# A change to a kernel

A Trainium2 kernel in raw Bass. Each change is traced through the code before it is run; then its result is given, and at the end why.

## The inputs

From the reference program:

~~~python
D_MODEL = 1024
BATCH = 1
SEQ = 256
DEPTH = 2
N_MIXERS = 2
N_RWKV_LAYERS = (DEPTH + 1) // 2
N_DSA_LAYERS = DEPTH // 2
N_META = 16
D_FF = 2816
NORM_EPS = 1e-6
HEAD_DIM = 64
ROPE_DIM = HEAD_DIM // 4
ROPE_THETA = 500000.0
RWKV_HEADS = D_MODEL // HEAD_DIM
D_DECAY_LORA = 64
D_AAA_LORA = 64
D_GATE_LORA = 160
RWKV_LN_EPS = 64e-5
ATT_HEADS = D_MODEL // HEAD_DIM
ATT_KV_HEADS = 4
ATT_GROUP = ATT_HEADS // ATT_KV_HEADS
IDX_HEADS = 8
IDX_DIM = 64
TOPK_MAX = 256
Q_BLOCK = 128
ATT_Q_W = ATT_HEADS * HEAD_DIM
ATT_KV_W = ATT_KV_HEADS * HEAD_DIM
IDX_Q_W = IDX_HEADS * IDX_DIM
ATT_SPLITS = (ATT_Q_W, ATT_Q_W + ATT_KV_W, ATT_Q_W + 2 * ATT_KV_W,
              ATT_Q_W + 2 * ATT_KV_W + IDX_Q_W, ATT_Q_W + 2 * ATT_KV_W + IDX_Q_W + IDX_DIM)
ATT_IN_W = ATT_Q_W + 2 * ATT_KV_W + IDX_Q_W + IDX_DIM + IDX_HEADS
DEPTH_2 = 1
RET_HEADS = 4
RET_DV = D_MODEL // RET_HEADS
RET_DK = RET_DV // 2
RET_CHUNK = 128
SC_WIDTH = D_MODEL
CONV_WIDTH = 3
NSA_DH = 64
WINDOW = 512
def setup_inputs(seed=0):
    out = dict(first_inputs(seed))
    for name, value in second_inputs(seed + 1).items():
        if name != "x":
            out[name + "_2"] = value
    return out
def setup_inputs(seed=0):
    import zlib
    import numpy as np
    out = dict(_drawn_inputs(seed))
    spreads = {}
    factors = {'rk_w1': 2.879,
     'rk_w2': 3.019,
     'rk_k_k': 2.696,
     'at_q_g': 8.0,
     'at_k_g': 8.0,
     'attn_norm_w_2': 3.171,
     'ret_norm_w_2': 39.097,
     'nsa_cmp_pos_2': 200.0,
     'ffn_norm_w_2': 15.925,
     'final_norm_w_2': 20.354,
     'nsa_cmp_w1_2': 3.472,
     'nsa_cmp_w2_2': 3.124}
    for name, (base, spread) in spreads.items():
        noise = np.random.default_rng([zlib.crc32(name.encode()), seed]).standard_normal(out[name].shape)
        drawn = base * np.exp(spread * noise) if base else spread * noise
        out[name] = __import__('jax').numpy.asarray(drawn.astype(out[name].dtype))
    for name, factor in factors.items():
        out[name] = (out[name] * factor).astype(out[name].dtype)
    return out
~~~

## The kernel

This version passes the check below. Parts that the changes do not touch are left out, as marked.

~~~python
from contextlib import ExitStack
import numpy as np
import concourse.bass as bass
from concourse import mybir
ALU = mybir.AluOpType
ACT = mybir.ActivationFunctionType
F32 = mybir.dt.float32
F32R = mybir.dt.float32r
AX_X = mybir.AxisListType.X
P = 128
D = 1024
DT = D // P
SEQ = 256
N_META = 16
T = SEQ + N_META
CHUNKS = [(0, N_META), (N_META, P), (N_META + P, P)]
# ... lines 17 to 26 left out
HALF_ROWS = 64
# ... lines 28 to 90 left out
for _n, _s in (("ident", (P,)), ("ones", (P,)), ("eps", (4,)), ("head_ones", (P,)), ("rope_swap", (P,)), ("ret_swap", (P,)),
               ("level", (LEVELS - 1, HALF_ROWS)), ("level_0t", (HALF_ROWS,)), ("eye", (HALF_ROWS,)), ("tri", (2, P)), ("reset", (T,)), ("cos", (T,)), ("sin", (T,)),
# ... lines 93 to 99 left out
def constants():
    c = {n: np.zeros((P,) + s, np.float32) for n, (_, s) in CONSTS.items()}
    r = np.arange(P)
    c["ident"][:] = np.eye(P)
# ... lines 104 to 110 left out
    for n in range(LEVELS - 1):
        m = 1 << n
        t, s = r[:, None] % HALF_ROWS, r[None, :HALF_ROWS]
        c["level"][:, n] = (t // (2 * m) == s // (2 * m)) & (t // m % 2 == 1) & (s // m % 2 == 0)
    c["level_0t"][:] = np.tile(c["level"][:HALF_ROWS, 0].T, (2, 1))
    c["eye"][:] = np.tile(np.eye(HALF_ROWS), (2, 1))
# ... lines 117 to 119 left out
    for t0, _ in CHUNKS:
# ... lines 121 to 130 left out
    for n, (t0, size) in enumerate(CHUNKS):
# ... lines 132 to 147 left out
def build(nc, stream, x_in, params, consts, decay, out):
    with ExitStack() as ctx:
# ... lines 150 to 153 left out
        S = Semaphores()
# ... lines 155 to 195 left out
        ps = ctx.enter_context(nc.psum_tensor("ps", [P, 8, 512], F32))
        def const(name):
            at, shape = CONSTS[name]
            v = con[:, at:at + int(np.prod(shape))]
            return v.rearrange("p (a b) -> p a b", a=shape[0]) if len(shape) == 2 else v
        def param(name, n=0):
            at = PARAMS[name][0] + 8 * n
            return par[:, at:at + 8]
        def column(name, n=0):
            at = PARAMS[name][0] + n
            return par[:, at:at + 1]
        def eps(n):
            at = CONSTS["eps"][0] + n
            return con[:, at:at + 1]
        def carve(owner, *shapes):
            at, views = 0, []
            for shape in shapes:
                n = int(np.prod(shape))
                v = owner[:, at:at + n]
                if len(shape) == 2:
                    v = v.rearrange("p (a b) -> p a b", a=shape[0])
                if len(shape) == 3:
                    v = v.rearrange("p (a b c) -> p a b c", a=shape[0], b=shape[1])
                if len(shape) == 4:
                    v = v.rearrange("p (a b c d) -> p a b c d", a=shape[0], b=shape[1], c=shape[2])
                views.append(v)
                at += n
            assert at <= owner.shape[1], at
            return views
        ident, ones, head_ones = const("ident"), const("ones"), const("head_ones")
# ... lines 226 to 232 stand in the diff
        DECAY = float(np.exp(-0.5))
        in_parts = nc.alloc_sbuf_tensor_at("in_parts", [P, 2 * DT * T], F32, offset=alone - 2 * DT * T * 4)
        r_high = nc.alloc_sbuf_tensor_at("r_high", [P, DT, T], F32R, offset=alone + 48 * T * 4)
        r_low = nc.alloc_sbuf_tensor_at("r_low", [P, DT, T], F32R, offset=alone + 16 * T * 4)
        mixed = in_parts[:, DT * T:2 * DT * T].rearrange("p (a t) -> p a t", a=DT)
        def flat(v):
            return v.rearrange("p a t -> p (a t)")
        y_split = [nc.alloc_sbuf_tensor_at(name, [P, DT, T], F32R, offset=alone + at * T * 4)
                   for name, at in (("time_mix_high", 72), ("time_mix_low", 64))]
        sizes = [C for _, C in CHUNKS]
        even = carve(group, *[(6, P)] * 3, *[(4, 2, C) for C in sizes] * 2,
                     *[(4, B) for B in RK_SIDE] * 2, *[(4, HALF_ROWS)] * 4, (6, P))
        beside_levels = carve(in_parts, *[(4, B) for B in RK_SIDE] * 2, (2, T), (2, T), (4, HD), (4, HD), *[(4, 2, N_META)] * 2,
                              *[(4, HALF_ROWS)] * 4)
        odd = [carve(flat(v), *shapes) for v, shapes in (
            (T1[:, :, :], [(4, 2, P)] * 2), (T2[:, :, :], [(4, 2, P)] * 2), (A[:, 24:32, :], [(6, P)] * 2))]
        rk_tm = (even[0:3], [even[19], *odd[2]])
        rk_lb = (even[3:6], [beside_levels[10], odd[0][0], odd[1][0]])
        rk_lk = (even[6:9], [beside_levels[11], odd[0][1], odd[1][1]])
        rk_xt, rk_x, rk_ym = (even[9:12], beside_levels[3:6]), even[12:15], beside_levels[0:3]
        rk_square, rk_root, rk_z, rk_sa = beside_levels[6:10]
        rk_upper = [[None, *v] for v in (even[15:17], beside_levels[12:14])]
        rk_lower = [[None, *v] for v in (even[17:19], beside_levels[14:16])]
        rk_mid, rk_mid_exp, rk_end, rk_ends, states = carve(small, (3, 8), (3, 8), (3, 8), (2, 8, 2), (4, 2, HD))
        rk_s = states.rearrange("p (c u) a v -> p c u a v", c=2)
        rk_lora = rms
        (rk_head_rows,) = carve(group[:, 2 * SPLIT_RING * HALF * P:], (DT, 2, HD))
        at_flat = A[:, :, :].rearrange("p a t -> p (a t)")
# ... lines 261 to 280 left out
        DSA_STEPS = [(4 * n + g, g, n, CHUNKS[n + 1][0], CHUNKS[n + 1][0] + P,
                      [(k0, KC, at_vtm[0:KC, kc, g, :, :].rearrange("p a v -> p (a v)")) for kc, (k0, KC) in enumerate(CHUNKS[:n + 2])])
                     for n in range(2) for g in range(4)]
        NSA_STEPS = []
        for g in range(4):
            for c in range(2):
                keys = (c + 1) * P
                for branch in (1, 2, 0):
                    if branch:
                        k, bias = ns_k[:, 4 * branch - 4 + g, 0:keys], const("neg")[:, 1 + c, N_META:N_META + keys]
                        parts = [(kc * P, P, ns_vtm[kc][:, branch - 1, g, :, :].rearrange("p a v -> p (a v)"))
                                 for kc in range(c + 1)]
                    else:
                        k, bias = ns_cmp_k[:, g * N_CMP:(g + 1) * N_CMP], const("neg_cmp")[:, c, :]
# ... lines 295 to 307 left out
        def rk_level_bank(c, i):
            C, B = CHUNKS[c][1], RK_SIDE[c]
            bank, at = ((4, 64 * i), (max(i - 1, 0), 0), (2 + max(i - 1, 0), 0))[c]
            return ps[0:C, bank, at:at + 4 * B].rearrange("p (q t) -> p q t", q=4)
# ... lines 312 to 315 left out
        def masked(g, c, i):
            return MASKS.index((g, c, i)) + 1
# ... lines 318 to 322 left out
        for name, kt, nt in PLAN:
# ... lines 324 to 326 left out
            for i in range(nt):
                if name == "ffn":
                    by = "act" if i % 2 == 0 else "dve"
                elif name == "ffn2" or (name == "sc_in" and i >= 16):
# ... lines 331 to 397 left out
        def _(pe):
# ... lines 399 to 408 left out
            def out_tile(bank, pos, rhs, kt, turn=None, size=T, before_k=None):
                for k in range(kt):
# ... lines 411 to 416 left out
                    elif used_pending[0]:
# ... lines 418 to 459 left out
            def linear_by_two(name, rhs):
                s = stage_number(name)
                _, kt, nt = PLAN[s]
                for i in range(nt):
                    tile = tiles_before[s] + i
                    bank_free(tile)
                    for k in range(kt):
# ... lines 467 to 470 left out
                        elif used_pending[0]:
# ... lines 472 to 492 left out
            def feed_forward(f, size=T, tokens=slice(0, T)):
# ... lines 494 to 499 left out
                def pair(turn, p):
                    for half in range(2):
                        if conv:
                            value, step, name = d + 2 * (p - 2) + half + 1, 2 * RING, "dve_emptied"
                        elif half == 0:
# ... lines 505 to 547 left out
            def rk_turn(g, c):
                t0, C = CHUNKS[c]
                now = slice(t0, t0 + C)
                before = 3 * g + c
                if g:
                    pe.wait_ge(S["rk_masked"], 2 * before)
                if c == 0:
                    pe.wait_ge(S["rk_prepared"], g + 1)
                settle(C)
                for i, first in enumerate((32, 8, 16)):
                    for u in range(2):
                        n = 2 * i + u
                        mm = pe.transpose(ps[0:C, rk_banks(g, c) + n // 4, n % 4 * P:(n % 4 + 1) * P],
                                          A[:, first + 2 * g + u, now], ident)
                mm.then_inc(S["rk_turned"], 1)
            def rk_score(g, c, i):
                t0, C = CHUNKS[c]
                now = slice(t0, t0 + C)
                before = 3 * g + c
                if i == 0:
                    pe.wait_ge(S["rk_tm_copied"], before + 1)
                else:
                    pe.wait_ge(S["rk_masked"], masked(g, c, 0))
                settle(C)
                for q, par, u, p in rk_heads:
                    tile = 2 * g + u
                    o = ps[0:C, rk_banks(g, c) + par, u * 256:(u + 1) * 256].rearrange("p (a t) -> p a t", a=2)[:, :, 0:C]
                    mm = pe.matmul(o, A[p:p + HD, (32, 8)[i] + tile, now], AL[p:p + HD, 8 + tile:33 + tile:24, now],
                                   start=True, stop=True)
# ... lines 577 to 588 stand in the diff
                    if n == LEVELS - 1:
# ... lines 590 to 601 stand in the diff
                for q in range(4):
                    if n == LEVELS - 1:
                        mm = pe.matmul(ot[TOP, q, :], y[BOTTOM, q, :], rk_lower[g % 2][c][BOTTOM, q, :],
                                       start=True, stop=True)
                        continue
                    for b in RK_BLOCKS[c] if n < nl - 1 else ():
                        if n < LEVELS - 2 or b == TOP:
                            pe.matmul(o[b, q, :], xt[b, q, :], y[b, q, :], start=True, stop=True)
                    for b in RK_BLOCKS[c]:
                        mm = pe.matmul(ot[b, q, :], y[b, q, :], xt[b, q, :], start=True, stop=True)
                mm.then_inc(S[f"rk_merge{c}_ready"], 1)
            def rk_levels(g):
                for n in range(LEVELS):
                    chunks = [c for c in RK_ORDER if n < RK_LEVELS[c]]
                    for c in chunks:
                        rk_under(g, c, n)
                        yield
                    for c in chunks if n else ():
                        rk_merge(g, c, n)
                        yield
            def rk_chain_banks(g):
                return (7, 6) if g == 3 else (5, 5)
            def rk_right(g, c):
                t0, C = CHUNKS[c]
                if c:
                    pe.wait_ge(S["rk_state_ready"], g * 2 + c)
                if (g or c) and (g < 3 or c == 0):
                    pe.wait_ge(S["rk_y_copied"], 3 * g + c)
                if c == 0 and g:
# ... lines 631 to 640 left out
            def rk_solve(g, c):
                C = CHUNKS[c][1]
                pe.wait_ge(S["rk_z_copied"], 3 * g + c + 1)
                pe.wait_ge(S[f"rk_x{c}_added"], (g + 1) * RK_COUNT[c])
                settle(C)
                for q in range(4):
                    o = ps[0:C, 5, q * HD:(q + 1) * HD]
                    if c:
                        pe.matmul(o[TOP, :], rk_upper[g % 2][c][:, q, :], rk_z[:, q, :], start=True, stop=True)
                        mm = pe.matmul(o[BOTTOM, :], rk_lower[g % 2][c][:, q, :], rk_z[:, q, :], start=True, stop=True)
                    else:
                        mm = pe.matmul(o, rk_xt[g % 2][c][0:C, q, :], rk_z[0:C, q, :], start=True, stop=True)
                mm.then_inc(S["rk_sa_ready"], 1)
            def rk_update(g, c):
                C = CHUNKS[c][1]
# ... lines 656 to 666 left out
            def rk_output(g, c):
                t0, C = CHUNKS[c]
                now = slice(t0, t0 + C)
                tm, lb, lk = rk_tm[g % 2][c], rk_lb[g % 2][c], rk_lk[g % 2][c]
# ... lines 671 to 677 left out
                for u in range(2):
                    pair = [(2 * par + u, par, HD * par, ps[HD * par:HD * (par + 1), rk_chain_banks(g)[1], u * P:u * P + C])
                            for par in range(2)]
                    for q, par, p, o in pair:
                        pe.matmul(o, rk_sa[0:C, q, :], lb[0:C, q, 1, :], start=True, stop=False)
# ... lines 683 to 688 left out
            def rk_mean(g):
                pe.wait_ge(S["rk_y_copied"], 3 * g + 3)
                pe.wait_ge(S["rk_x0_added"], min(g + 2, 4) * RK_COUNT[0])
# ... lines 692 to 699 left out
            def rk_beside(g):
                before, after = g - 1, g + 1
                if g == 3:
                    pe.wait_ge(S["rk_masked"], len(MASKS))
                gate = linear_by_two("rk_g1", lambda k: A[:, 40 + k, :]) if g == 3 else iter(())
                for c in range(3):
# ... lines 706 to 708 left out
                    if c:
                        yield 7 * c + 1
                        next(gate, None)
                        if g < 3:
                            rk_turn(after, c - 1)
# ... lines 714 to 716 left out
                    if c:
                        yield 7 * c + 3
                        next(gate, None)
                        if g < 3:
                            rk_score(after, c - 1, 0)
# ... lines 722 to 724 left out
                    if c:
                        yield 7 * c + 5
                        next(gate, None)
                        if g < 3:
                            rk_score(after, c - 1, 1)
# ... lines 730 to 734 left out
                if g < 3:
                    yield 21
                    rk_turn(after, 2)
                    for i in range(2):
                        yield 23 + 2 * i
                        rk_score(after, 2, i)
# ... lines 741 to 759 left out
            def rk_norms():
                yield 1
                pe.wait_ge(S["rk_kk_squared"], DT)
                for i in range(DT):
                    mm = pe.matmul(ps[0:16, 3, 0:T], const("pick_head")[:, 14 - 2 * i:30 - 2 * i], A[:, i, :],
# ... lines 765 to 801 left out
            for c in (1, 2):
                pe.wait_ge(S[f"rk_x{c}_added"], 4 * RK_COUNT[c])
# ... lines 804 to 825 left out
            def index_heads(n, i):
                t0, keys = CHUNKS[n + 1][0], CHUNKS[n + 1][0] + P
# ... lines 828 to 835 left out
            def dsa_index():
# ... lines 837 to 843 left out
                for n, (t0, C) in enumerate(CHUNKS[1:]):
                    mm = pe.transpose(ps[:, 3, n * P:(n + 1) * P], A[:, 19, t0:t0 + C], ident)
# ... lines 846 to 857 left out
                for g in range(4):
                    mm = pe.matmul(ps[:, 3, 0:T], const("pick")[0:HD, 96 - 32 * g:224 - 32 * g], A[0:HD, 28 + g, :],
# ... lines 860 to 866 left out
                for c, (t0, C) in enumerate(CHUNKS):
# ... lines 868 to 872 left out
                    for j in range(2):
                        mm = pe.transpose(ps[0:C, 3, j * P:(j + 1) * P], A[:, 12 + j, t0:t0 + C], ident)
# ... lines 875 to 893 left out
            for n, (t0, C) in enumerate(CHUNKS[1:]):
# ... lines 895 to 911 left out
            def ds_turn(n, g, c, t0, keys, parts):
# ... lines 913 to 915 left out
                for kc, (k0, KC, _) in enumerate(parts):
                    for h in range(4):
                        mm = pe.transpose(ps[0:KC, 4 + kc, h * P:(h + 1) * P], at_p[:, n % 2, h, k0:k0 + KC], ident)
# ... lines 919 to 948 left out
            def retention():
# ... lines 950 to 962 left out
                for n in range(4):
# ... lines 964 to 969 left out
                    for j in range(4):
                        mm = pe.transpose(ps[:, 7, j * P:(j + 1) * P], ret_o[:, j0 + j, c * P:(c + 1) * P], ident)
# ... lines 972 to 998 left out
            def nsa():
# ... lines 1000 to 1006 left out
                def turn(n, g, c, branch, keys, bias, parts):
# ... lines 1008 to 1010 left out
                    for kc, (k0, KC, _) in enumerate(parts):
                        for q in range(4):
                            mm = pe.transpose(ps[0:KC, 5 + kc, q * P:(q + 1) * P], ns_p[:, n % 2, q, k0:k0 + KC],
                                              ident)
# ... lines 1015 to 1049 left out
            for c in range(2):
                for j in range(4):
                    pe.transpose(ps[:, 3 + c, j * P:(j + 1) * P], ns_v[:, j, c * P:(c + 1) * P], ident)
                mm = pe.transpose(ps[:, 5, c * P:(c + 1) * P], ns_g[:, c * P:(c + 1) * P], ident)
# ... lines 1054 to 1081 left out
        def _(act):
            def copy(o, i, scale=1.0):
                return act.activation(o, i, ACT.Copy, scale=scale)
# ... lines 1085 to 1119 left out
            def high_part(half, turn=None):
# ... lines 1121 to 1127 left out
                copy(w_high[:, half % SPLIT_RING, :], wring[:, slot, h * HALF * P:(h + 1) * HALF * P]
# ... lines 1129 to 1156 left out
            def input_high(n, tokens, source):
                for k in range(DT):
                    act.wait_ge(S["normed_ready"], DT * [m for m in SPLIT_NORMS if m not in LATE].index(n) + k + 1)
                    copy(in_high[:, k, tokens], source[:, k, tokens]).then_inc(S["in_high_ready"], 1)
            def feed_forward(f, size=T, tokens=slice(0, T)):
# ... lines 1162 to 1167 left out
                def hidden_high(turn, p):
# ... lines 1169 to 1171 left out
                    copy(hid_high[:, at, TB], ps[:, 5 + p % 2:6 + p % 2, SEQ:2 * SEQ]
                         ).then_inc(S["hidden_high_ready"], 1)
                def pair(turn, p):
                    after = lambda value, step: value if turn is None else turn * step + value
                    if conv:
                        at = PARAMS["ffn_conv"][0]
                        for half in range(2):
# ... lines 1179 to 1182 left out
                            if half == 0 and (turn is not None or p >= 2):
                                act.wait_ge(S["hidden_ready"], after(p - 1, RING))
                            act.wait_ge(S["linear_ready"], after(base + 2 * p + half + 1, 2 * RING))
# ... lines 1186 to 1190 left out
                        act.wait_ge(S["dve_emptied"], after(d + 2 * p + 1, 2 * RING))
                        act.activation(ps[:, 5 + p % 2, 0:SEQ], conv_out[:, p % 2, 0, TB], ACT.Silu
                                       ).then_inc(S["silu_ready"], 1)
                    else:
                        act.wait_ge(S["gate_scaled"], after(FT * f + p + 1, RING))
                        act.wait_ge(S["dve_emptied"], after(d + p - 1, RING))
# ... lines 1197 to 1213 left out
            def rk_turned(g, c):
                C = CHUNKS[c][1]
# ... lines 1216 to 1219 left out
                copy(tm[0:C, 0:4, :], ps[0:C, bank, :].rearrange("p (a t) -> p a t", a=4))
                copy(tm[0:C, 4:6, :], ps[0:C, bank + 1, 0:256].rearrange("p (a t) -> p a t", a=2)
                     ).then_inc(S["rk_tm_copied"], 1)
            def rk_solved(g, c):
                C = CHUNKS[c][1]
                act.wait_ge(S["rk_sa_ready"], 3 * g + c + 1)
                copy(rk_sa[0:C, :, :], ps[0:C, 5, 0:256].rearrange("p (a t) -> p a t", a=4)
                     ).then_inc(S["rk_sa_copied"], 1)
            def rk_out(g, c):
                t0, C = CHUNKS[c]
                act.wait_ge(S["rk_y_ready"], 3 * g + c + 1)
                copy(A[:, 8 + 2 * g:10 + 2 * g, t0:t0 + C],
# ... lines 1232 to 1241 left out
            def rk_high(*tiles):
                for k in tiles:
                    act.wait_ge(*emptied("rk_g2", k))
                    copy(y_split[0][:, k, :], A[:, 8 + k, :]).then_inc(S["rk_y_high"], 1)
# ... lines 1246 to 1257 left out
            def mixed_high(name, high, low, *tiles):
                for k in tiles:
                    act.wait_ge(S["rk_mixed_" + name], k + 1)
                    copy(high[:, k, :], low[:, k, :]).then_inc(S["rk_high"], 1)
# ... lines 1262 to 1271 left out
            for i in split_tiles("rk_k"):
                gain = param("k_k")[:, i:i + 1]
                u = finished("rk_k", i)
                copy(T0[:, i, :], u, gain)
                act.activation(A[:, i, :], u, ACT.Square, scale=gain).then_inc(S["rk_kk_squared"], 1)
            decays = A[:, 24:32, :]
            for i in split_tiles("rk_r"):
                u = finished("rk_r", i)
                if i == 0:
                    act.wait_ge(S["rk_kk_summed"], 1)
                copy(A[:, i, :], u).then_inc(S["act_emptied"], 1)
                if i < 4:
                    mixed_high("v", in_high, mixed, 2 * i, 2 * i + 1)
                if i == 2:
                    act.wait_ge(S["rk_kk_clamped"], 1)
                    act.activation(rms[0:16, 1, :], rms[0:16, 0, :], ACT.Sqrt).then_inc(S["rk_kk_rooted"], 1)
                if i == 5:
                    act.wait_ge(S["rk_logs_ready"], 1)
                    act.activation(T2[:, :, :], decays, ACT.Exp, scale=DECAY).then_inc(S["rk_exps_ready"], 1)
            for i in split_tiles("rk_v"):
                copy(A[:, 16 + i, :], finished("rk_v", i)).then_inc(S["act_emptied"], 1)
                if i == 0:
                    for c, (t0, C) in enumerate(CHUNKS):
                        act.activation(T1[:, :, t0], rk_mid[:, c, :], ACT.Exp, scale=DECAY)
                        ins = act.activation(T1[:, :, t0 + 1:t0 + C], decays[:, :, t0:t0 + C - 1], ACT.Exp, scale=-DECAY)
                    ins.then_inc(S["rk_exps_ready"], 1)
                if i == 1:
                    act.drain()
                    act.activation(decays, decays, ACT.Exp, scale=-DECAY)
                    act.activation(rk_mid_exp, rk_mid, ACT.Exp, scale=-DECAY).then_inc(S["rk_exps_ready"], 1)
# ... lines 1302 to 1307 stand in the diff
                    if g:
                        rk_solved(g - 1, c)
                        rk_out(g - 1, c)
                if g < 3:
                    rk_turned(g + 1, 2)
                else:
                    linear("rk_g1", lambda i: rk_lora[:, i, :], lambda i: ACT.Sigmoid)
                if g:
                    rk_spread(g - 1)
            first = half_at(PLAN_STARTS[stage_number("rk_o")])
            for c, tiles in enumerate(((0,), (1, 2), (3, 4, 5))):
                rk_solved(3, c)
                rk_out(3, c)
                rk_high(*tiles)
                if c < 2:
                    high_parts_to(first + c + 1)
            rk_spread(3)
            rk_high(6, 7)
            split_linear("rk_o")
            norm(2, T, full)
            feed_forward(1)
            norm(3, T, full)
            feed_forward(2)
            begin("at_in")
            norm(4, T, full)
            input_high(4, full, T0)
            def dsa_inputs():
                for i in split_tiles("at_in"):
                    tile, of = tiles_before[stage_number("at_in")] + i, AT_TILES[i]
                    act.wait_ge(S["linear_ready"], tile + 1)
                    ins = copy(A[:, of, :], ps[:, BANK[tile], 0:T])
# ... lines 1339 to 1342 left out
            def relu(n, i):
                batch = 4 * n + i
                keys = CHUNKS[n + 1][0] + P
# ... lines 1346 to 1348 left out
            def dsa_index():
                yield 9
                act.wait_ge(S["ds_wi_turned"], 1)
                for n in range(2):
                    ins = copy(ds_wi[:, n, :], ps[:, 3, n * P:n * P + 8], 8 ** -0.5 * HD ** -0.5)
# ... lines 1354 to 1364 left out
                for c, (t0, C) in enumerate(CHUNKS):
                    yield 15 + c
                    act.wait_ge(S["ds_v_turned"], c + 1)
                    copy(at_vtm[0:C, c, :, :, :], twice(ps[0:C, 3, 0:256], C)).then_inc(S["ds_v_copied"], 1)
# ... lines 1369 to 1386 left out
            def ds_copies(n, g, c, t0, keys, parts):
                act.wait_ge(S["ds_turned_probs"], n + 1)
                for kc, (k0, KC, _) in enumerate(parts):
                    ins = copy(at_pt[0:KC, kc, :, :], ps[0:KC, 4 + kc, :].rearrange("p (a t) -> p a t", a=4))
                ins.then_inc(S["ds_probs_copied"], 1)
            def ds_o_copy(n, g, c, t0, keys, parts):
                act.wait_ge(S["ds_o_ready"], n + 1)
                for half in range(2):
                    p = slice(HD * half, HD * half + HD)
                    o = ps[p, 7, :].rearrange("p (u r t) -> p r u t", u=2, r=2)[:, half, :, :]
                    copy(A[p, 2 * g:2 * g + 2, t0:t0 + P], o)
                    ins = copy(out_high[p, 2 * g:2 * g + 2, t0:t0 + P], o)
# ... lines 1399 to 1415 left out
            def retention():
                for n in range(4):
# ... lines 1418 to 1420 left out
                    copy(ret_vt[:, c, j0:j0 + 4, :], ps[:, 7, :].rearrange("p (j v) -> p j v", j=4)
                         ).then_inc(S["ret_v_copied"], 1)
                for half in range(2):
                    yield 28 + half
                    act.wait_ge(S["ret_o_ready"], half + 1)
                    copy(ret_o[:, 4 * half:4 * half + 4, :], heads(3 + 2 * half)).then_inc(S["ret_o_copied"], 1)
# ... lines 1427 to 1430 left out
                for k in range(DT):
                    yield 44 + k
                    act.wait_ge(S["ret_y_ready"], k + 1)
                    copy(y_high[:, k, :], ret_o[:, k, :]).then_inc(S["ret_high"], 1)
# ... lines 1435 to 1443 left out
            for c in range(2):
                for a in range(2):
                    copy(ns_vtm[c][:, a, :, :, :], twice(ps[:, 3 + c, a * 256:(a + 1) * 256], P))
                ins = copy(ns_gate[:, c, :], ps[:, 5, c * P:c * P + 48])
# ... lines 1448 to 1454 left out
            for n in range(2):
                ins = copy(ns_cmp_twice[n][0:N_CMP, :, :, :], values[:, 2 * n:2 * n + 2, :, :])
            ins.then_inc(S["act_emptied"], 1)
            def nsa():
# ... lines 1459 to 1465 left out
                def copies(n, g, c, branch, keys, bias, parts):
                    act.wait_ge(S["ns_turned_probs"], n + 1)
                    for kc, (k0, KC, _) in enumerate(parts):
                        ins = copy(ns_pt[branch][0:KC, kc, :, :], ps[0:KC, 5 + kc, :].rearrange("p (a t) -> p a t", a=4))
                    ins.then_inc(S["ns_probs_copied"], 1)
                def o_copy(n, g, c, *rest):
                    act.wait_ge(S["ns_o_ready"], 2 * g + c + 1)
                    for half in range(2):
                        p = slice(HD * half, HD * half + HD)
                        ins = copy(ns_q[p, 2 * g:2 * g + 2, c * P:(c + 1) * P],
                                   ps[p, 7, half * 256:(half + 1) * 256].rearrange("p (u t) -> p u t", u=2))
                    ins.then_inc(S["ns_o_copied"], 1)
                def rounded(k):
                    copy(y_high[:, k, :], ns_q[:, k, :]).then_inc(S["ns_high"], 1)
# ... lines 1480 to 1494 left out
            def gate(name, i, before):
# ... lines 1496 to 1498 left out
                copy(gates[:, i, :], ps[:, BANK[tile], 0:SEQ]).then_inc(S["act_emptied"], 1)
# ... lines 1500 to 1502 left out
            def conv_high(k):
                act.wait_ge(*emptied("sc_in", 16 + k))
                copy(y_high[:, k, :], sc_c[:, k, :]).then_inc(S["sc_high"], 1)
            def mixer_branches():
# ... lines 1507 to 1510 left out
                for i in split_tiles("sc_in", lambda i: sc_b[:, i, :] if i < 8 else sc_c[:, i - 8, :], size=SEQ):
                    if i >= 16:
# ... lines 1513 to 1515 left out
                        copy(sc_c[:, i - 16, :], ps[:, BANK[tile], 0:SEQ], par[:, at:at + 1]
# ... lines 1517 to 1530 left out
            for i in split_tiles("nsa_out"):
                tile = tiles_before[stage_number("nsa_out")] + i
                act.wait_ge(S["mix_ready"], i + 1)
                copy(mix_high[:, i, :], ps[:, BANK[tile], 0:SEQ]).then_inc(S["mix_high_ready"], 1)
# ... lines 1535 to 1564 left out
        def _(dve):
            def tt(o, a, b, op):
                return dve.tensor_tensor(o, a, b, op)
# ... lines 1568 to 1571 left out
            def tokens_of(v, n):
                return v.unsqueeze(1).to_broadcast([v.shape[0], n, v.shape[1]])
# ... lines 1574 to 1622 left out
            def conv_feed_forward(s):
# ... lines 1624 to 1627 left out
                def after(turn, value, step):
                    return value if turn is None else turn * step + value
                def pair(turn, p):
                    for half in range(2):
                        tap = lambda n: par[:, col(turn, at + 44 * n + 22 * half + p)]
                        u, dst = ps[:, (base + 2 * p + half) % 4, :], conv_out[:, p % 2, half, :]
                        dve.wait_ge(S["conv_scaled"], after(turn, 2 * p + half + 1, 4))
                        stt(dst[:, N_META + 1:T], u[:, 0:SEQ - 1], tap(1), dst[:, N_META + 1:T], ALU.mult, ALU.add)
                        dve.drain()
                        stt(dst[:, N_META + 2:T], u[:, 0:SEQ - 2], tap(0), dst[:, N_META + 2:T], ALU.mult, ALU.add
                            ).then_inc(S["dve_emptied"], 1)
                def product(turn, p):
                    dve.drain()
                    dve.wait_ge(S["silu_ready"], after(turn, p + 1, 2))
                    tt(ps[:, 5 + p % 2, SEQ:2 * SEQ], ps[:, 5 + p % 2, 0:SEQ], conv_out[:, p % 2, 1, TB], ALU.mult
                       ).then_inc(S["hidden_ready"], 1)
                def low_part(turn, p):
                    dve.wait_ge(S["hidden_high_ready"], after(turn, p + 1, 2))
# ... lines 1646 to 1658 left out
            def residual(name, nth=0, size=T, tokens=slice(0, T), factor=1.0, then=None):
                s = stage_number(name, nth)
                for i in range(DT):
                    tile = tiles_before[s] + i
                    dve.wait_ge(S["linear_ready"], tile + 1)
                    stt(X[:, i, tokens], ps[:, BANK[tile], 0:size], factor, X[:, i, tokens], ALU.mult, ALU.add
# ... lines 1665 to 1683 left out
            def mix(name, o, k):
                m = "rwkvag".index(name)
                return stt(o, T2[:, k, :], param("mix", m)[:, k:k + 1], H[:, k, :], ALU.mult, ALU.add
# ... lines 1687 to 1690 left out
            R, K, V, W, B, G = (A[:, 8 * i:8 * i + 8, :] for i in range(6))
            def rk_prepare(g):
                v = slice(2 * g, 2 * g + 2)
                dve.drain()
                tt(B[:, v, :], B[:, v, :], T0[:, v, :], ALU.mult)
# ... lines 1696 to 1699 left out
                tt(B[:, v, :], B[:, v, :], T2[:, v, :], ALU.mult)
# ... lines 1701 to 1703 left out
            def rk_inputs():
                for k in range(DT):
                    mix("a", T1[:, k, :], k)
                dve.tensor_copy(rk_head_rows[0:16, :, :, :], ident[0:16, 0:16].rearrange("p (a b) -> p a b", a=DT)
# ... lines 1708 to 1719 left out
                for k in range(DT + 1):
# ... lines 1721 to 1723 left out
                    if k < DT:
                        dve.wait_ge(S["rk_kk_squared"], k + 1)
                        stt(K[:, k, :], B[:, k, :], -1.0, u, ALU.add, ALU.mult)
                        dve.tensor_tensor_scan(W[:, k, :], const("reset"), W[:, k, :], 0.0, ALU.mult, ALU.add)
                    if k:
                        u = ps[:, BANK[tile - 1], 0:T]
                        stt(K[:, k - 1, :], K[:, k - 1, :], param("k_a")[:, k - 1:k], u, ALU.mult, ALU.add
                            ).then_inc(S["dve_emptied"], 1)
                for c, (t0, C) in enumerate(CHUNKS):
# ... lines 1733 to 1736 left out
                for c, (t0, C) in enumerate(CHUNKS):
# ... lines 1738 to 1750 left out
                dve.wait_ge(*emptied("rk_r", 7))
                dve.drain()
                for k in range(DT):
                    stt(H[:, k, :], R[:, k, :], param("r_k")[:, k:k + 1], K[:, k, :], ALU.mult, ALU.mult
                        ).then_inc(S["rk_bonus_in"], 1)
                dve.wait_ge(S["rk_exps_ready"], 3)
                for _ in rk_prepare(0):
                    pass
                for half in range(2):
                    v = slice(4 * half, 4 * half + 4)
                    dve.wait_ge(*emptied("rk_v", 4 * half + 3))
                    dve.wait_ge(S["rk_bonus_summed"], half + 1)
                    tt(H[:, v, :], ps[:, 4:8, 0:T], V[:, v, :], ALU.mult).then_inc(S["rk_bonus_read"], 1)
                for _ in rk_prepare(1):
                    pass
                for c, (t0, C) in enumerate(CHUNKS):
                    dve.tensor_copy(rk_end[:, c, :], W[:, :, t0 + C - 1])
                dve.drain()
                tt(rk_end[:, 0:2, :], rk_end[:, 0:2, :], rk_mid_exp[:, 1:3, :], ALU.mult)
                dve.drain()
                for par in range(2):
                    dve.tensor_scalar(rk_ends[:, :, :, par], rk_end[:, 0:2, :], head_ones[:, HD * par:HD * par + 1], None,
                                      ALU.mult)
            def rk_mask(g, c, i):
                C = CHUNKS[c][1]
                mask = tri[0:C, :, 0:C].unsqueeze(1).to_broadcast([C, 4, 2, C])
                o = (rk_lb, rk_lk)[i][g % 2][c]
                dve.wait_ge(S["rk_products_ready"], 2 * (3 * g + c) + i + 1)
# ... lines 1779 to 1797 stand in the diff
                    for c in chunks:
                        C, B = CHUNKS[c][1], RK_SIDE[c]
                        dve.wait_ge(S[f"rk_under{c}_ready"], g * RK_LEVELS[c] + (n + 1))
                        if n == LEVELS - 1:
                            ins = dve.tensor_copy(rk_ym[c][BOTTOM, :, :], rk_level_bank(c, 0)[BOTTOM, :, :])
                        else:
                            ins = tt(rk_ym[c][0:C, :, :], rk_level_bank(c, 0), tokens_of(level[0:C, n, 0:B], 4), ALU.mult)
                        ins.then_inc(S[f"rk_under{c}_masked"], 1)
                        yield
                    for c in chunks:
                        C = CHUNKS[c][1]
                        dve.wait_ge(S[f"rk_merge{c}_ready"], g * (RK_LEVELS[c] - 1) + n)
                        o, ot = rk_level_bank(c, 1), rk_level_bank(c, 2)
                        if n == LEVELS - 1:
                            ins = dve.tensor_copy(lower[c][TOP, :, :], ot[TOP, :, :])
                        elif n == LEVELS - 2:
                            tt(rk_x[c][TOP, :, :], o[TOP, :, :], rk_x[c][TOP, :, :], ALU.add
                               ).then_inc(S[f"rk_x{c}_added"], 1)
                            tt(upper[c][TOP, :, :], ot[TOP, :, :], xt[c][TOP, :, :], ALU.add)
                            ins = tt(lower[c][BOTTOM, :, :], ot[BOTTOM, :, :], xt[c][BOTTOM, :, :], ALU.add)
                        else:
                            if n < RK_LEVELS[c] - 1:
                                tt(rk_x[c][0:C, :, :], o, rk_x[c][0:C, :, :], ALU.add).then_inc(S[f"rk_x{c}_added"], 1)
                            ins = tt(xt[c][0:C, :, :], ot, xt[c][0:C, :, :], ALU.add)
                        ins.then_inc(S[f"rk_x{c}_added"], 1)
                        yield
            def rk_right(g, c):
                C = CHUNKS[c][1]
                dve.wait_ge(S["rk_z_ready"], 3 * g + c + 1)
                dve.tensor_copy(rk_z[0:C, :, :], ps[0:C, 5, 0:256].rearrange("p (q v) -> p q v", q=4)
                                ).then_inc(S["rk_z_copied"], 1)
            def rk_state(g, c):
# ... lines 1830 to 1832 left out
                if c:
                    tt(rk_s[:, 1, :, :, :], v, rk_s[:, 0, :, :, :], ALU.add)
# ... lines 1835 to 1839 left out
            def rk_center(g):
                Y = A[:, 8 + 2 * g:10 + 2 * g, :]
                dve.wait_ge(S["rk_y_summed"], g + 1)
                stt(Y, ps[:, 4:6, 0:T], -1.0 / HD, Y, ALU.mult, ALU.add).then_inc(S["rk_y_centered"], 1)
            def rk_finish(g):
# ... lines 1845 to 1853 left out
                for at, k, u in tiles:
                    ins = stt(A[:, at, :], A[:, at, :], param("lnx_b")[:, k:k + 1], H[:, k, :], ALU.add, ALU.add)
# ... lines 1856 to 1860 left out
                    tile = tiles_before[stage_number("rk_g2")] + k
                    dve.wait_ge(S["linear_ready"], tile + 1)
                    tt(A[:, 8 + k, :], ps[:, BANK[tile], 0:T], A[:, 8 + k, :], ALU.mult).then_inc(S["dve_emptied"], 1)
            def rk_low(*tiles):
                for k in tiles:
                    dve.wait_ge(S["rk_y_high"], k + 1)
                    tt(y_split[1][:, k, :], A[:, 8 + k, :], y_split[0][:, k, :].bitcast(F32), ALU.subtract
                       ).then_inc(S["rk_y_split"], 1)
            def rk_beside(g):
                before, after = g - 1, g + 1
                finish = rk_finish(g - 2) if g >= 2 else iter(())
                if g == 0:
                    for n in range(2):
                        for i, _ in enumerate(rk_prepare(2 + n)):
                            yield 3 * n + i + 1
                for c in range(3):
                    if g:
                        yield 7 * c + 1
                        rk_right(before, c)
                    if g >= 2:
                        yield 7 * c + 2
                        next(finish)
                    if c and g < 3:
                        yield 7 * c + 4
                        rk_mask(after, c - 1, 0)
                    if g and c < 2:
                        yield 7 * c + 5
                        rk_state(before, c)
# ... lines 1889 to 1898 stand in the diff
            full = slice(0, T)
            dve.wait_ge(S["params_loaded"], 16)
            dve.wait_ge(S["x_loaded"], 16)
            for k in range(DT):
                rest(0, k, full)
            feed_forward(0)
            dve.wait_ge(S["consts_loaded"], 16)
# ... lines 1906 to 1915 stand in the diff
            for c, tiles in enumerate(((0, 1), (2, 3), (4, 5))):
                rk_right(3, c)
                if c < 2:
                    next(finish)
                    rk_state(3, c)
                else:
                    next(finish)
                rk_gate(*tiles)
            rk_low(0, 1, 2)
            rk_center(3)
            rk_low(3, 4, 5)
            for _ in rk_finish(3):
                pass
            rk_gate(6, 7)
            rk_low(6, 7)
            residual("rk_o", then=2)
            feed_forward(1)
            residual("ffn_out", 1, factor=0.5, then=3)
            feed_forward(2)
            residual("ffn_out", 2, factor=0.5)
            norm(4, T, full, param("norm", 4))
            for i, gain in enumerate(("q_g", "k_g")):
                dve.tensor_scalar(at_swap[:, i, :], rope_swap, column(gain), None, ALU.mult)
            def ds_select(n):
                keys = CHUNKS[n + 1][0] + P
                score, a, b = T2[:, 0, 0:keys], T2[:, 1, 0:keys], T2[:, 2, 0:keys]
                causal, neg = const("causal")[:, n + 1, 0:keys], const("neg")[:, n + 1, 0:keys]
                for h in range(8):
# ... lines 1944 to 1951 left out
                    else:
                        dve.drain()
                        ins = stt(score, u, ds_wi[:, n, h:h + 1], score, ALU.mult, ALU.add)
# ... lines 1955 to 1959 left out
                tt(a, score, neg, ALU.add)
# ... lines 1961 to 1969 left out
                dve.tensor_scalar(at_bias[:, n, 0:keys], b, -NEG, NEG, ALU.mult, ALU.add
                                  ).then_inc(S["ds_selected"], 1)
            dve.wait_ge(S["ds_swapped"], 1)
            tt(A[:, 32:37, :], ps[:, 3:8, 0:T], tokens_of(const("sin"), 5), ALU.mult).then_inc(S["ds_swap_read"], 1)
            tt(A[:, 14:19, :], A[:, 14:19, :], tokens_of(const("cos"), 5), ALU.mult)
            dve.drain()
            tt(A[:, 14:19, :], A[:, 14:19, :], A[:, 32:37, :], ALU.add).then_inc(S["ds_roped"], 1)
# ... lines 1977 to 1980 left out
            tt(A[:, 32:36, :], ps[:, 4:8, 0:T], tokens_of(const("sin"), 4), ALU.mult).then_inc(S["ds_swap_read"], 1)
            stt(A[:, 8:12, :], A[:, 8:12, :], column("k_g"), tokens_of(const("cos"), 4), ALU.mult, ALU.mult)
            dve.drain()
            tt(A[:, 8:12, :], A[:, 8:12, :], A[:, 32:36, :], ALU.add)
# ... lines 1985 to 1989 left out
            tt(A[:, 32:40, TB], ps[:, 4:8, :].rearrange("p b (u t) -> p (b u) t", u=2),
               tokens_of(const("sin")[:, TB], 8), ALU.mult)
            stt(A[:, 0:8, TB], A[:, 0:8, TB], column("q_g"), tokens_of(const("cos")[:, TB], 8), ALU.mult, ALU.mult)
            dve.drain()
            tt(A[:, 0:8, TB], A[:, 0:8, TB], A[:, 32:40, TB], ALU.add).then_inc(S["ds_q_ready"], 1)
# ... lines 1995 to 1999 left out
            def ds_biased(n, g, c, t0, keys, parts):
                p = at_p[:, n % 2, :, 0:keys]
                dve.wait_ge(S["ds_logits"], n + 1)
                tt(p, ps[:, 0:4, 0:keys], tokens_of(at_bias[:, c, 0:keys], 4), ALU.add).then_inc(S["ds_biased"], 1)
# ... lines 2004 to 2033 left out
            tt(ret_tmp, ps[:, 3:7, :].rearrange("p b (u t) -> p (b u) t", u=2), tokens_of(const("ret_sin"), DT),
               ALU.mult)
            tt(ret_qk, ret_qk, tokens_of(const("ret_cos"), DT), ALU.mult)
            dve.drain()
            tt(ret_qk, ret_qk, ret_tmp, ALU.add).then_inc(S["ret_roped"], 1)
# ... lines 2039 to 2044 left out
            for j in range(2):
                stt(pair(ret_o, j), heads(3), -1.0 / SEQ, pair(ret_o, j), ALU.mult, ALU.add)
# ... lines 2047 to 2057 left out
            for kv, blk in enumerate((ns_blk_k, ns_blk_v)):
                dve.wait_ge(*emptied("nsa_in", 11 + 4 * kv))
                for half in range(2):
                    p = slice(HD * half, HD * half + HD)
                    for m0 in range(2):
                        for g in range(4):
# ... lines 2064 to 2067 left out
                            ins = tt(o, src[:, half::2, m0:m0 + N_CMP], pos, ALU.add)
# ... lines 2069 to 2078 left out
            def nsa():
                def biased(n, g, c, branch, keys, bias, *rest):
# ... lines 2081 to 2083 left out
                    stt(p, heads(3)[:, :, 0:nk], HD ** -0.5, tokens_of(bias, 4), ALU.mult, ALU.add
# ... lines 2085 to 2117 left out
            def mixer_branches():
# ... lines 2119 to 2127 left out
                for i in range(DT):
# ... lines 2129 to 2136 left out
                    stt(x[:, 1:SEQ], u[:, 0:SEQ - 1], tap(1), x[:, 1:SEQ], ALU.mult, ALU.add)
                    dve.drain()
                    stt(u[:, SEQ + 2:2 * SEQ], u[:, 0:SEQ - 2], tap(0), x[:, 2:SEQ], ALU.mult, ALU.add)
# ... lines 2140 to 2147 left out
                for i in range(DT):
# ... lines 2149 to 2152 left out
                    tt(merged[:, i, :], u[:, 0:SEQ], merged[:, i, :], ALU.add).then_inc(S["dve_emptied"], 1)
# ... lines 2154 to 2157 left out
            for i in range(DT + 1):
                if i < DT:
# ... lines 2160 to 2163 left out
                    tt(u[:, 0:SEQ], u[:, 0:SEQ], merged[:, i, :], ALU.add).then_inc(S["mix_ready"], 1)
# ... lines 2165 to 2253 left out
~~~

## The check

Each version is built for the chip and then run in the instruction-level simulator with its race detector on. The run must end, and the outputs must be finite and agree with the reference within bounds. A version can fail by a data race, a semaphore race, a deadlock, NaN or inf, wrong values, a read of memory that it has not written, or a refusal by the build. The simulator fills memory that was never written with NaN and refuses most reads of bytes that still belong to an earlier tile.

## Change 1, to the kernel above

~~~diff
--- before.py
+++ after.py
@@ -226,7 +226,7 @@
         rope_swap, ret_swap, level, tri = const("rope_swap"), const("ret_swap"), const("level"), const("tri")
         RK_ORDER = (1, 2, 0)
         RK_LEVELS = [C.bit_length() - 1 for _, C in CHUNKS]
-        RK_COUNT = [2 * n - 1 for n in RK_LEVELS]
+        RK_COUNT = [2 * n - 3 for n in RK_LEVELS]
         RK_SIDE = [min(C, HALF_ROWS) for _, C in CHUNKS]
         RK_BLOCKS = [[slice(b, b + B) for b in range(0, C, B)] for (_, C), B in zip(CHUNKS, RK_SIDE)]
         TOP, BOTTOM = slice(0, HALF_ROWS), slice(HALF_ROWS, P)
@@ -577,12 +577,14 @@
                 mm.then_inc(S["rk_products_ready"], 1)
             def rk_under(g, c, n):
                 C = CHUNKS[c][1]
-                if n:
-                    pe.wait_ge(S[f"rk_x{c}_added"], g * RK_COUNT[c] + 2 * n - (c > 0))
-                else:
-                    pe.wait_ge(S["rk_masked"], masked(g, c, 0 if g else 1))
+                if n == 0:
+                    pe.wait_ge(S[f"rk_xt{c}_begun"], g + 1)
                     if c == 0 and g >= 2:
                         pe.wait_ge(S["rk_y_rooted"], g - 1)
+                elif n == 1:
+                    pe.wait_ge(S[f"rk_x{c}_begun"], g + 1)
+                else:
+                    pe.wait_ge(S[f"rk_x{c}_added"], g * RK_COUNT[c] + 2 * n - 2 - (c > 0))
                 settle(C)
                 o, lb, x = rk_level_bank(c, 0), rk_lb[g % 2][c], rk_x[c]
                 for q in range(4):
@@ -590,12 +592,15 @@
                         mm = pe.matmul(o[BOTTOM, q, :], lb[TOP, q, 0, BOTTOM], x[TOP, q, :], start=True, stop=True)
                     else:
                         for b in RK_BLOCKS[c]:
-                            mm = pe.matmul(o[b, q, :], lb[b, q, 0, b], x[b, q, :] if n else ident[b, b],
-                                           start=True, stop=True)
+                            if n:
+                                mm = pe.matmul(o[b, q, :], lb[b, q, 0, b], x[b, q, :], start=True, stop=True)
+                            else:
+                                mm = pe.matmul(o[b, q, :], rk_xt[g % 2][c][b, q, :], ident[b, b], start=True, stop=True)
                 mm.then_inc(S[f"rk_under{c}_ready"], 1)
             def rk_merge(g, c, n):
                 C, nl = CHUNKS[c][1], RK_LEVELS[c]
-                pe.wait_ge(S[f"rk_x{c}_added"], g * RK_COUNT[c] + 2 * n)
+                if n > 1:
+                    pe.wait_ge(S[f"rk_x{c}_added"], g * RK_COUNT[c] + 2 * n - 2)
                 pe.wait_ge(S[f"rk_under{c}_masked"], g * (nl - 1) + n)
                 settle(C)
                 o, ot, xt, y = rk_level_bank(c, 1), rk_level_bank(c, 2), rk_xt[g % 2][c], rk_ym[c]
@@ -1302,6 +1307,9 @@
             for c in range(3):
                 rk_turned(0, c)
             for g in range(4):
+                for c in RK_ORDER:
+                    act.wait_ge(S[f"rk_under{c}_ready"], g * RK_LEVELS[c] + 1)
+                    copy(rk_x[c][0:CHUNKS[c][1], :, :], rk_level_bank(c, 0)).then_inc(S[f"rk_x{c}_begun"], 1)
                 for c in range(3):
                     if c and g < 3:
                         rk_turned(g + 1, c - 1)
@@ -1779,19 +1787,19 @@
                 bank = rk_banks(g, c)
                 v = ps[0:C, bank:bank + 2, :].rearrange("p b (u a t) -> p (b u) a t", u=2, a=2)[:, :, :, 0:C]
                 tt(o[0:C, :, :, :], v, mask, ALU.mult).then_inc(S["rk_masked"], 1)
+            def rk_begin(g, c):
+                C, B, xt = CHUNKS[c][1], RK_SIDE[c], rk_xt[g % 2][c]
+                dve.drain()
+                for b in RK_BLOCKS[c]:
+                    tt(xt[b, :, :], rk_lb[g % 2][c][b, :, 0, b], tokens_of(const("level_0t")[b, 0:B], 4), ALU.mult)
+                if c and g < 2:
+                    dve.memset(rk_upper[g][c][BOTTOM, :, :], 0.0)
+                dve.drain()
+                tt(xt[0:C, :, :], xt[0:C, :, :], tokens_of(const("eye")[0:C, 0:B], 4), ALU.add
+                   ).then_inc(S[f"rk_xt{c}_begun"], 1)
             def rk_levels(g):
                 xt, upper, lower = rk_xt[g % 2], rk_upper[g % 2], rk_lower[g % 2]
                 for c in RK_ORDER:
-                    C, B = CHUNKS[c][1], RK_SIDE[c]
-                    for b in RK_BLOCKS[c]:
-                        tt(xt[c][b, :, :], rk_lb[g % 2][c][b, :, 0, b], tokens_of(const("level_0t")[b, 0:B], 4), ALU.mult)
-                    dve.wait_ge(S[f"rk_under{c}_ready"], g * RK_LEVELS[c] + 1)
-                    tt(rk_x[c][0:C, :, :], rk_level_bank(c, 0), tokens_of(level[0:C, 0, 0:B], 4), ALU.mult)
-                    if c and g < 2:
-                        dve.memset(upper[c][BOTTOM, :, :], 0.0)
-                    dve.drain()
-                    for x in (rk_x[c][0:C, :, :], xt[c][0:C, :, :]):
-                        tt(x, x, tokens_of(const("eye")[0:C, 0:B], 4), ALU.add).then_inc(S[f"rk_x{c}_added"], 1)
                     yield
                 for n in range(1, LEVELS):
                     chunks = [c for c in RK_ORDER if n < RK_LEVELS[c]]
@@ -1889,10 +1897,14 @@
                     if c and g < 3:
                         yield 7 * c + 6
                         rk_mask(after, c - 1, 1)
+                        yield 7 * c + 7
+                        rk_begin(after, c - 1)
                 if g < 3:
                     for i in range(2):
                         yield 24 + 2 * i
                         rk_mask(after, 2, i)
+                    yield 26
+                    rk_begin(after, 2)
                 if g:
                     yield 27
                     rk_center(before)
@@ -1906,10 +1918,12 @@
             residual("ffn_out", 0, factor=0.5)
             rk_norm()
             rk_inputs()
-            for i in range(2):
-                for c in range(3):
-                    rk_mask(0, c, i)
-            dve.drain()
+            for c in range(3):
+                rk_mask(0, c, 0)
+            for c in RK_ORDER:
+                rk_begin(0, c)
+            for c in range(3):
+                rk_mask(0, c, 1)
             for g in range(4):
                 beside(rk_levels(g), rk_beside(g))
             finish = rk_finish(2)
~~~

### Trace

**1. Hunks in order.**
- `RK_COUNT` becomes `2n-3`.
- PE `rk_under`: level 0 waits on `rk_xt{c}_begun` in place of `rk_masked`, and level 1 waits on `rk_x{c}_begun`. Later levels wait on `rk_x{c}_added` less 2.
- PE level 0 product: stationary operand is now `rk_xt`, not `lb`; result goes to `rk_level_bank(c, 0)`.
- `rk_merge`: no `added` wait at n=1, the others less 2.
- ACT: per group, three copies from `rk_level_bank(c, 0)` to `rk_x[c]`.
- DVE: new `rk_begin` writes `rk_xt` and zeroes `rk_upper`. The level 0 work leaves `rk_levels`.
- DVE `rk_beside`: `rk_begin(after, ...)` at 14, 21 and 26.
- DVE prologue: masks i=0, then three begins, then masks i=1; one `drain` removed.

**2. Do the new counts agree?**
`RK_LEVELS` is 4, 7, 7. For c=0, levels 1 and 2 give two increments each and level 3 gives one: 5 = 2·4-3. For c=1, levels 1 to 4 give 8, level 5 gives 2 and level 6 gives 1: 11 = 2·7-3. Before level n there have been 2(n-1). The under wait 2n-2-(c>0) takes the x add alone for c>0, as x is added first; at n=6 that is 9, the x add of level 5. For c=0 it waits for both. The merge wait of 2n-2 matches. `rk_solve` with `(g+1) * RK_COUNT[c]` still means the whole group.

**3. Is the new level 0 arithmetic equal?**
`rk_begin` forms xt = lb·level_0t + eye. PE forms `rk_xt.T @ ident[b, b]`, which is lbᵀ·level_0 + eye, since `level_0t` is the transpose of level 0's first 64 rows. The old code masked lbᵀ and added eye on DVE, giving the same value. The shape [C, 4, B] agrees on both sides of the ACT copy. ScalarE may read PSUM and write SBUF, so that operand is legal.

**4. Is `rk_xt` free when begun early?**
`rk_begin(2, 0)` runs in `rk_beside(1)` at 14 and writes `rk_xt[0][0]`. Its last reader is `rk_solve(0, 0)`. DVE has by then passed `rk_state(0, 0)` at 5 and `rk_right(0, 1)` at 8, whose wait `rk_z_ready` comes from PE's later `rk_right(0, 1)`. PE matmuls complete in program order, so that read is over. For c>0, `rk_solve` reads upper and lower, not xt, and the xt readers were the levels of the previous like-numbered group. The two `drain` calls cover mask to begin and multiply to add.

**5. Do ACT's early waits close a cycle?**
At g=0, ACT waits for `rk_under1_ready` ≥ 1, which PE gives after `rk_xt1_begun` ≥ 1. DVE reaches that after three i=0 masks, which need scores fed by `rk_turned(0, c)`, issued earlier by ACT. At g=2, under(2, 0, 0) needs `rk_y_rooted` ≥ 1. The ACT code for that precedes the new copies provided it lies in `rk_spread(0)` or before; its body is left out. No cycle shows in the printed lines.

**6. Which banks do the group 0 scores hold?**
The body of `rk_banks` is left out, so its values have to follow from its users. `rk_score(0, c, 0)` waits only on `rk_tm_copied` ≥ c+1, and `rk_turn(0, c)` on nothing that concerns masks. `rk_score(0, c, 1)` waits only for `masked(0, c, 0)`. DVE masks in the order (0,0,0), (0,1,0), (0,2,0), (0,0,1), (0,1,1), (0,2,1).

Could chunks share one pair of banks? Then score(0, 1, 1) would follow score(0, 0, 1) into it on `masked(0, 1, 0)` = 2, while mask (0,0,1) is only the fourth. That would break the passing code. So the three chunks hold three disjoint pairs `bank, bank+1` of the eight banks.

Every such pair contains one even bank. Three of the four even banks 0, 2, 4, 6 are therefore in use, hence at least two of 0, 2, 4.

**7. What does level 0 of group 0 write?**
`rk_level_bank(c, 0)` is bank 0 for c=1, bank 2 for c=2 and bank 4 for c=0. The writes cover columns 0:256 on all partitions for c=1 and 2, and columns 0:64 on 16 partitions for c=0. Scores use columns `u * 256 + a * 128 + t` from partition 0. Column 0 of partition 0 is in both, so the bytes overlap whichever chunk holds the bank, and the bank × quadrant is shared too.

**8. What orders those writes after the i=1 mask reads?**
The removed line was `pe.wait_ge(S["rk_masked"], masked(g, c, 0 if g else 1))`. For g=0 it demanded the i=1 mask: (0,0,1) and (0,1,1) for c=1, then all six for c=2, with c=0 last in `RK_ORDER`. For g>0 it asked only for i=0.

The replacement is `rk_xt{c}_begun` ≥ 1. DVE's new prologue is mask (0,0,0), (0,1,0), (0,2,0), begin 1, begin 2, begin 0, then mask (0,0,1), (0,1,1), (0,2,1). The increment from `rk_begin(0, 1)` fires with all three i=1 masks not yet issued. PE then runs under(0,1,0) into bank 0, under(0,2,0) into bank 2 and under(0,0,0) into bank 4.

Could another PE wait cover it? The scores themselves wait for `masked(0, c, 0)`, at most 3. In `rk_beside(0)` the first turn is at c=1, `yield 7 * c + 1` = 8, with the wait of 6 inside `rk_turn`. That is after the level 0 unders. The PE prologue lines are left out and unchanged; the old in-function wait is the one that did this ordering.

So `rk_mask(0, c, 1)`, reading `ps[0:C, bank:bank + 2, :]`, is unordered against the PE writes in at least two of banks 0, 2 and 4. In practice PE writes first and the score is destroyed. The PSUM page says the hardware does not arbitrate a TensorE write against a VectorE read of one bank and quadrant.

**9. Remaining places.**
For n=1, the merge relies on `under_masked`, issued on DVE after the previous group's adds; level 1's under waits for ACT's copy before overwriting bank (c, 0). For g>0, `rk_begin(after, c-1)` follows mask i=0 and i=1. The under then writes bank (c, 0), last read before PE's own waits on group g's levels 5 and 6 for c>0. These do not show a second fault.

**10. Weighing.**
Counts, arithmetic and buffer reuse hold. The group 0 prologue lets PE overwrite score banks that DVE has not read, with nothing between the two accesses. The forecast is a data race in PSUM, met at the first level 0 product; wrong lk or lb values would follow from it. The residual doubt is the unseen `rk_banks` and PE prologue.

Verdict before the run: it fails with a data race (chance of passing: 8 in 100).

### Result

The version failed with a data race.

~~~text
PsumBankConflict: PSUM bank conflict (core 0): DVE READ(ps) and the earlier Activation READ(ps) both use PSUM bank 0, partitions 0-31, and nothing orders them: the earlier instruction is Activation instruction #229 and engine DVE is only synchronized with Activation instructions through #228.
Prior Instruction I-13770 : ACT Activation wait:S[rk_under1_ready]>=1 out=[dt.float32@group_57_set+7296:[[9664, 128], [1, 256]]] in=[dt.float32@ps_set:[[4096, 128], [1, 256]], 0, 1, 0] func=ActivationFunctionType.Copy  update:S[rk_x1_begun]++1
Current Instruction I-16572 : DVE TensorTensor wait:S[rk_products_ready]>=4 out=[dt.float32@group_57_set+4608:[[9664, 128], [1, 1024]]] in=[dt.float32@ps_set:[[4096, 128], [1, 1024]], dt.float32@con_52_set+1156:[[4658, 128], [0, 4], [1, 256]]] op=AluOpType.mult  update:S[rk_masked]++1
~~~

## Trying a fix

Step 8 found this. The current instruction, with `rk_products_ready` at 4, is `rk_mask(0, 1, 1)`. The prior one, I-13770, is ACT's new copy behind `rk_under1_ready` at 1; both use bank 0. PE must again wait for the i=1 mask, which orders its write and ACT's copy.

~~~diff
--- before.py
+++ after.py
@@ -580,4 +580,6 @@
                 if n == 0:
                     pe.wait_ge(S[f"rk_xt{c}_begun"], g + 1)
+                    if g == 0:
+                        pe.wait_ge(S["rk_masked"], masked(0, c, 1))
                     if c == 0 and g >= 2:
                         pe.wait_ge(S["rk_y_rooted"], g - 1)
~~~

In group 0, PE waits for `rk_masked` at 5, 6 and 4 for chunks 1, 2 and 0, as before the change, and ACT's copies follow PE. DVE reaches these masks without needing level 0, so no cycle appears. Later groups issue `rk_begin` after both masks. The remaining risk is a hidden fault in ACT's early waits or in memory that `rk_begin` writes earlier, since some bodies are left out. Chance of passing: 85 in 100.

The patched version passed the check.

The pass confirms that, with the added wait, the build, the race detector and the outputs hold in the simulator; the patched version was not run on a chip. It cures the fault. Group 0 gives up the overlap of PE's level 0 products with the i=1 masks of their own and earlier chunks. The added wait is one way to do this: moving each `rk_begin(0, c)` behind `rk_mask(0, c, 1)` would also order them. The 5, 6 and 4 rest on the left-out `MASKS`.

## Why change 1 failed

Before the change, the wait on `masked(g, c, 0 if g else 1)` kept PE's group 0 product, and so everything released by it, behind the i=1 mask. The rule is the check's and the PSUM page's in the Trainium skill: two engines must not access one bank and quadrant unordered. That page measures wrong data when a ScalarE read and a VectorE read collide; the product overwriting the score would do harm without any overlap in time.

The trace in hindsight. The forecast before the run was right. Step 8 decided it, and it holds: the `rk_masked` wait was lost while `rk_begin` moved ahead of the i=1 masks. The counts of step 2 hold too.

The message names ACT's copy against the mask, where step 8 gave PE's write; both follow from the same missing order, but the trace never listed that copy as a party. Step 6 inferred the banks without the left-out `rk_banks`, and its sharing argument tried only chunks 0 and 1. The result settles bank 0: chunk 1's mask reads it. Banks 2 and 4 stay unconfirmed by the message. Step 10 names `lb` wrongly among the values at risk: all three i=0 masks, which fill `rk_lb`, come before the first `rk_begin(0, c)`, so of the two only `rk_lk` could be spoiled by these products. Step 5 left the place of the `rk_y_rooted` signal to unseen code; the patched version ran to its end, so no deadlock lay there.

To carry over. When a producer's wait is swapped for a signal from an earlier point, list every access the old wait covered, and check that the new signal, or another wait, still comes after each of them for the first group as well as the later ones.
